# A change to a kernel

A Trainium2 kernel in raw Bass. Each change is traced through the code before it is run; then its result is given, and at the end why.

## The inputs

From the reference program:

~~~python
D_MODEL = 1024
BATCH = 1
SEQ = 256
DEPTH = 2
N_META = 16
N_HEADS = 16
N_KV_HEADS = 4
HEAD_DIM = 64
GROUP = N_HEADS // N_KV_HEADS
WINDOW = 128
BLOCK = 128
ATTN_SCALE = 1.0 / math.sqrt(HEAD_DIM)
Q_DIM = N_HEADS * HEAD_DIM
KV_DIM = N_KV_HEADS * HEAD_DIM
QKV_DIM = Q_DIM + 2 * KV_DIM
NEG_INF = -1e30
NUM_BUCKETS = 32
MAX_EXACT = NUM_BUCKETS // 2
MAX_DISTANCE = 128
RWKV_HEAD = 64
RWKV_HEADS = D_MODEL // RWKV_HEAD
D_DECAY_LORA = 64
D_AAA_LORA = 64
D_GATE_LORA = 160
GN_EPS = 64e-5
D_FF = int(round(8 * D_MODEL / 3 / 256)) * 256
N_EXPERTS = 8
TOP_K = 2
D_FF_EXPERT = 7 * D_MODEL // 2
ALPHA = (2 * DEPTH) ** 0.25
BETA = (8 * DEPTH) ** -0.25
LN_EPS = 1e-5
N_ATTN = (DEPTH + 1) // 2
N_RWKV = DEPTH // 2
kernel_name = "hybrid_swa_sink_rwkv7_moe_deepnorm"
~~~

The reference program's inputs, by name, type and shape:

~~~text
x: float32 [1, 256, 1024]
meta_tokens: float32 [16, 1024]
rel_bias: float32 [32, 16]
ln_mix_g: float32 [2, 1024]
ln_mix_b: float32 [2, 1024]
ln_ffn_g: float32 [2, 1024]
ln_ffn_b: float32 [2, 1024]
attn_w_qkv: float32 [1, 1024, 1536]
attn_b_qkv: float32 [1, 1536]
attn_sinks: float32 [1, 16]
attn_w_o: float32 [1, 1024, 1024]
rwkv_mu: float32 [1, 6, 1024]
rwkv_w0: float32 [1, 1024]
rwkv_w1: float32 [1, 1024, 64]
rwkv_w2: float32 [1, 64, 1024]
rwkv_a0: float32 [1, 1024]
rwkv_a1: float32 [1, 1024, 64]
rwkv_a2: float32 [1, 64, 1024]
rwkv_g1: float32 [1, 1024, 160]
rwkv_g2: float32 [1, 160, 1024]
rwkv_k_k: float32 [1, 1024]
rwkv_k_a: float32 [1, 1024]
rwkv_r_k: float32 [1, 16, 64]
rwkv_w_rkv: float32 [1, 3, 1024, 1024]
rwkv_lnx_g: float32 [1, 1024]
rwkv_lnx_b: float32 [1, 1024]
rwkv_w_o: float32 [1, 1024, 1024]
ffn_w_gu: float32 [1, 1024, 5632]
ffn_w_down: float32 [1, 2816, 1024]
moe_router: float32 [1, 1024, 8]
moe_w_gu: float32 [1, 8, 1024, 7168]
moe_w_down: float32 [1, 8, 3584, 1024]
~~~

## The kernel

This version passes the check below. Parts that the changes do not touch are left out, as marked.

~~~python
from contextlib import ExitStack
import numpy as np
import concourse.bass as bass
from concourse import mybir
from concourse.alu_op_type import AluOpType as ALU
F32, I32 = mybir.dt.float32, mybir.dt.int32
F32R = mybir.dt.float32r
ACT = mybir.ActivationFunctionType
AX = mybir.AxisListType
P = 128
D = 1024
KC = D // P
N_META, SEQ = 16, 256
# ... lines 14 to 16 left out
D_FF, D_FFE, EXPERTS = 2816, 3584, 8
# ... lines 18 to 106 left out
OUT_PIECE = D // QUADS
# ... lines 108 to 110 left out
BIG_EXPERT = BIG_GU + D_FFE * D // P // BIG
# ... lines 112 to 115 left out
CAP = 96
TOKENS = T - N_META
TT = TOKENS // P
PASSES = -(-TOKENS // CAP)
HALF = EXPERTS // 2 * CAP
JOBS = 2 * KC
X_BANK = [4, 5, 0, 1, 2, 3, 6, 7]
RT_LOGITS, RT_SEL, RT_EXP, RT_POS, RT_FLAG, RT_GATES = 1, 8, 10, 11, 13, 19
GN_NORMED, GN_SUM, GN_ROOT = 9, 17, 18
def gn_scaled(k):
    return GN_ROOT + (1 if k == 0 else 2 * k)
def gn_out(k):
    return GN_ROOT + (2 * k + 3 if k < KC - 1 else 2 * KC)
# ... lines 129 to 134 stand in the diff
BIG_SLOTS_AT, BIG_PUT, BIG_SCATTER = 0, 1, 1
BLK = 32
BLOCKS = CAP // BLK
MASKS = ["low2", "low2T", "upper_eq", "upper"] + [f"off{b}" for b in LEVELS] + ["eye64"]
def build(nc, A, OUT):
    ctx = ExitStack()
    with ctx:
        def sb(name, shape, dtype=F32):
            return ctx.enter_context(nc.sbuf_tensor(name, shape, dtype))
        def sem(name):
            return ctx.enter_context(nc.semaphore(name))
        ring = sb("ring", [P, SLOTS, TILES * P])
        h = sb("h", [P, KC, T])
        with nc.sbuf_tensor("z", [P, KC, T], F32) as z, nc.sbuf_tensor("sq", [P, KC, T], F32) as sq:
            pass
        z_r, sq_r = sb("z_rounded", [P, KC, T], F32R), sb("sq_rounded", [P, KC, T], F32R)
        rstd = sb("rstd", [P, T])
        eye = sb("eye", [P, P])
        ones_d = sb("ones_d", [P, P])
        same_head = sb("same_head", [P, P])
        mean_head = sb("mean_head", [P, P])
# ... lines 156 to 161 stand in the diff
            with ExitStack() as place:
                if start:
                    place.enter_context(nc.sbuf_tensor(f"before_{name}", [P, start], F32R))
# ... lines 165 to 170 stand in the diff
            v = memory[:, start:start + n]
            if len(shape) == 1:
                return v
# ... lines 174 to 186 left out
        def v_all(name, n=T):
            return vec[:, VCOL[name]:VCOL[name] + KC].unsqueeze(2).broadcast_to([P, KC, n])
# ... lines 189 to 254 left out
        x_all = sb("x_all", [P, KC, EXPERTS * CAP])
        hid_T = sb("hid_T", [P, GROUPS, BLOCKS, PIECE])
        hn_hi = sb("hn_hi", [P, TT, D], F32R)
        hn_lo = sb("hn_lo", [P, TT, D], F32R)
        ROWS_AT = KC * EXPERTS * CAP + GROUPS * BLOCKS * PIECE
        WORK_AT = ROWS_AT + 2 * TT * D
        experts = sb("experts", [P, ARENA - WORK_AT - 4 * TILES * P])
        w_hi = sb("w_hi", [P, 2, TILES * P], F32R)
        w_lo = sb("w_lo", [P, 2, TILES * P], F32R)
        put = sb("put", [P, EXPERTS, TOKENS], F32R)
        gates_hl = sb("gates_split", [P, TT, 2, EXPERTS], F32R)
        ones = sb("ones", [P, P])
        taken = [0]
        def next_of(*shape):
            taken[0] += int(np.prod(shape))
            return carve(taken[0] - int(np.prod(shape)), *shape, memory=experts)
        hid = next_of(BLOCKS, PIECE)
        y_rows = next_of(D)
        logits_T = y_rows[0:EXPERTS, 0:TOKENS]
        router = next_of(KC, EXPERTS)
        lg = next_of(TT, EXPERTS)
        cmp_a = next_of(TT, EXPERTS, EXPERTS)
        cmp_b = next_of(TT, EXPERTS, EXPERTS)
        before = next_of(EXPERTS, EXPERTS)
        sel = next_of(TT, EXPERTS)
        ex = next_of(TT, EXPERTS)
        top = next_of(TT)
        gates = next_of(TT, EXPERTS)
# ... lines 283 to 288 stand in the diff
        BIG_AT = ARENA - IN_ARENA * BIG
        assert WORK_AT + taken[0] <= BIG_AT and IN_ROWS * BIG <= 2 * TT * D
# ... lines 291 to 297 left out
        pick = sq_flat[:, 0:TT * EXPERTS * CAP].rearrange("p (t e c) -> p t e c", t=TT, e=EXPERTS)
        z_rows = z[:, :, :].rearrange("p k t -> p (k t)")[:, 0:TT * D].rearrange("p (t d) -> p t d", t=TT)
        gb = h[:, :, :].rearrange("p k t -> p (k t)")[:, 0:2 * D].rearrange("p (i d) -> p i d", i=2)
        stats, mean_var = rstd[:, 0:24].rearrange("p (t c) -> p t c", t=TT), rstd[:, 24:28].rearrange("p (t c) -> p t c", t=TT)
        off_mean, warm = rstd[:, 28:30], rstd[:, 30:31]
# ... lines 303 to 308 stand in the diff
        first_part, first_hi = [sem(f"first_slab_part{i}") for i in range(3)], sem("first_slab_quarters_rounded")
        part_hi, part_lo = sem("slab_quarters_rounded"), sem("slab_quarters_split")
# ... lines 311 to 340 left out
        scattered = sem("expert_out_scattered")
        zsum = [sem(f"residual{i}_added") for i in range(4)]
        z_front = [sem(f"residual{i}_six_tiles_summed") for i in range(3)]
# ... lines 344 to 352 left out
        pads = sem("pads_cleared")
# ... lines 354 to 358 left out
        rt_pe, rt_dve, rt_act = sem("router_products"), sem("router_vector_steps"), sem("router_scalar_steps")
        picked = sem("picks_built")
        yn_rounded, yn_split = sem("expert_out_rounded"), sem("expert_out_split")
        last_out = sem("blocks_of_last_expert_out_in_psum")
        y_moved_a, y_moved_v = sem("out_rows_moved_by_scalar"), sem("out_rows_moved_by_vector")
        slots_ps, slots_kept = sem("slot_gates_in_psum"), sem("slot_gates_kept")
        put_ps, put_kept = sem("puts_in_psum"), sem("puts_kept")
# ... lines 366 to 371 stand in the diff
            return ((6, 7, 5)[b], 0) if last else (6 + b // 2, OUT_PIECE * (b % 2))
        def moved(j, b, last=False):
            bank, at = out_at(b, last)
            return (y_rows[BLK * b:BLK * (b + 1), OUT_PIECE * j:OUT_PIECE * (j + 1)],
# ... lines 376 to 378 left out
        def _(sp):
# ... lines 380 to 391 left out
            def more_slabs(first, last, used):
                whole = -(-first // SLOTS), last // SLOTS
                for n in range(first, SLOTS * whole[0]):
                    sp.wait_ge(used, n - SLOTS + 1)
                    sp.dma_start(ring[:, n % SLOTS, :], A["slabs"][n, :, :]).then_inc(loaded[n % SLOTS], 16)
                with sp.Fori(*whole) as i:
                    for j in range(SLOTS):
                        sp.wait_ge(used, SLOTS * i + (j - SLOTS + 1))
                        sp.dma_start(ring[:, j:j + 1, :],
                                     A["slabs"][bass.ds(SLOTS * i + j, 1), :, :].rearrange("s p c -> p s c"))\
# ... lines 402 to 406 left out
            def load_big(j, n):
                sp.dma_start(big[j].unsqueeze(1), A["moe"][bass.ds(n, 1), :, :].rearrange("s p c -> p s c"))\
# ... lines 409 to 422 left out
            sp.wait_ge(rt_dve, RT_FLAG)
# ... lines 424 to 434 left out
            sp.dma_start(gb[:, :, :], A["last_norm"].unsqueeze(0).broadcast_to([P, 2, D])).then_inc(s_last_norm, 16)
            for c in range(4):
                t, at = last_part(c)
                sp.wait_ge(last_out_set, c + 1)
                sp.dma_start(OUT[:, t, at], z_rows[:, t, at]).then_inc(s_out, 16)
            sp.wait_ge(s_out, 16 * 4)
        @block.gpsimd
        def _(pool):
            pool.dma_start(bv[0:1, :], A["b_v"]).then_inc(s_bv, 16)
            pool.dma_start(sinks[:, :], A["sinks"].broadcast_to([P, HEADS])).then_inc(s_sinks, 16)
# ... lines 445 to 460 left out
            for tile, row, source, first, n in V_ROWS:
                rows = v_tail if source == 4 else vn[:, source, :]
                pool.dma_start(vn[row:row + n, tile, :], rows[first:first + n, :]).then_inc(s_vrows, 16)
# ... lines 464 to 483 left out
            def sum_front(l):
                cols = columns_of(l)
                pool.wait_ge(zsum[l], 2)
                pool.tensor_tensor(out=sq[:, KC - 1, cols], in0=z[:, 0, cols], in1=z[:, 1, cols], op=ALU.add)\
                    .then_inc(z_front[l], 1)
                for m in range(2, FRONT):
                    pool.wait_ge(zsum[l], m + 1)
                    pool.wait_ge(z_front[l], m - 1)
                    pool.tensor_tensor(out=sq[:, KC - 1, cols], in0=sq[:, KC - 1, cols], in1=z[:, m, cols], op=ALU.add)\
                        .then_inc(z_front[l], 1)
# ... lines 494 to 503 left out
            for part, c, *level in order:
                n, q = tokens_of(c), c % 2
                def mask(name):
                    i = MASKS.index(name)
                    return masks[:, i:i + 1, 0:n].broadcast_to([P, KC // 2, n])
                if part == "first":
                    for g in range(2):
                        at = (slice(None), slice(4 * g, 4 * g + 4), slice(0, n))
                        pool.wait_ge(c_dve, DV["b_ra", c, 0, g])
                        pool.tensor_tensor(out=ttm[q][at], in0=ltm[q][at], in1=mask("low2T"), op=ALU.mult)\
                            .then_inc(c_pool, 1)
                    for g in range(2):
                        at = (slice(None), slice(4 * g, 4 * g + 4), slice(0, n))
                        pool.wait_ge(c_pool, PV["ttm0", c, 0, g])
                        pool.tensor_tensor(out=ttm[q][at], in0=ttm[q][at], in1=mask("eye64"), op=ALU.add)\
                            .then_inc(c_pool, 1)
                elif part == "level":
                    for g in range(2):
# ... lines 522 to 524 left out
                        pool.tensor_tensor(out=otm[len(levels_done) % 2][at], in0=ltm[q][at],
                                           in1=mask(f"off{LEVELS[level[0]]}"), op=ALU.mult).then_inc(c_pool, 1)
                    levels_done.append((c, level[0]))
                elif part == "x" and c:
                    at = (slice(None), slice(None), slice(START[c], START[c] + n))
                    pool.tensor_tensor(out=z[at], in0=r_[at], in1=k_[at], op=ALU.mult).then_inc(rk_steps, 1)
                    pool.wait_ge(rk_steps, c)
                    pool.tensor_tensor(out=z[at], in0=z[at], in1=v_all("r_k", n), op=ALU.mult).then_inc(rk_set, 1)
            for m in range(KC):
                pool.wait_ge(gn_dve, GN_NORMED + m)
                pool.tensor_tensor(out=gated_y[:, m, TEXT], in0=r_[:, m, TEXT], in1=g_[:, m, TEXT], op=ALU.mult)\
                    .then_inc(gn_pool, 1)
            sum_front(2)
            pool.wait_ge(slab_used, SL_O2 + 1)
            pool.dma_start(router[:, :, :], A["router"]).then_inc(s_router, 16)
# ... lines 540 to 545 stand in the diff
                def mm(out, w, x, start, stop):
                    return pe.matmul(out, x, w, start=start, stop=stop) if tokens_stay else \
                        pe.matmul(out, w, x, start=start, stop=stop)
# ... lines 549 to 580 left out
            def layer_norm(l):
                cols = columns_of(l)
                n = (cols.stop - cols.start) // 4
                if l < 3:
                    pe.wait_ge(z_front[l], FRONT - 1)
                    mm = pe.matmul(PS[:, 0, cols], ones_d[:, :], sq[:, KC - 1, cols], start=True, stop=False)
                    if l == 0:
                        mm.then_inc(gu_free, 2)
                    for k in range(FRONT, KC):
                        pe.wait_ge(zsum[l], k + 1)
# ... lines 591 to 980 left out
            pe.wait_ge(rt_dve, RT_LOGITS)
# ... lines 982 to 988 left out
            pe.wait_ge(rt_dve, RT_SEL)
            for t in range(TT):
                for i in range(t + 1):
                    mm = pe.matmul(PS[:, 7, EXPERTS * t:EXPERTS * (t + 1)], ones[:, :] if i < t else tri[:, :],
                                   sel[:, i, :], start=i == 0, stop=i == t)
            mm.then_inc(rt_pe, 1)
            for t in range(TT):
                mm = pe.matmul(PS[0:1, 6, 32:32 + EXPERTS], ones[:, 0:1], sel[:, t, :], start=t == 0, stop=t == TT - 1)
            mm.then_inc(rt_pe, 1)
            keep_clock(14, 5)
            def gather(o):
                def rows_of(j, rows, first):
                    half, k = divmod(j, KC)
                    for t in range(TT):
                        mm = pe.matmul(PS[:, X_BANK[j % 8], 0:HALF], rows[:, t, P * k:P * k + P],
                                       pick[:, t, 4 * half:4 * half + 4, :].rearrange("p e c -> p (e c)"),
                                       start=first and t == 0, stop=not first and t == TT - 1)
# ... lines 1006 to 1013 left out
                for j in range(2, JOBS):
# ... lines 1015 to 1018 left out
                    if j == 6:
                        pe.wait_ge(rt_dve, RT_FLAG)
                    if j >= 8:
# ... lines 1022 to 1043 stand in the diff
                    to = put[0:CAP, e, P * t:P * (t + 1)]
# ... lines 1045 to 1052 stand in the diff
                            mm = pe.matmul(out(j, b), x(b), piece, start=first(b), stop=last, skip_group_check=True)
                    return mm
                def quad(j):
                    return slice(BLK * j, BLK * (j + 1))
# ... lines 1057 to 1066 stand in the diff
                        pe.wait_ge(rows_set, GROUPS * q + 1)
                    for c in range(2):
                        k = 2 * (i % PH) + c
                        mm = pieces(lambda j, b: PS[quad(j), bank + b, 0:PIECE],
                                    lambda b: x_all[:, k, CAP * e + BLK * b:CAP * e + BLK * (b + 1)],
                                    [(j, w[:, PIECE * (QUADS * c + j):PIECE * (QUADS * c + j + 1)]) for j in range(QUADS)],
                                    lambda b: k == 0, k == KC - 1)
# ... lines 1074 to 1080 stand in the diff
                        tiles.setdefault(t, []).append((j, w[:, OUT_PIECE * x:OUT_PIECE * (x + 1)]))
                    for t, parts in tiles.items():
                        g, c = divmod(t, KT)
                        if c == 0 and parts[0][0] == 0:
                            pe.wait_ge(hidT_set, GROUPS * q + (g + 1))
                        mm = pieces(lambda j, b: PS[quad(j), out_at(b, by_block)[0],
                                                    out_at(b, by_block)[1]:out_at(b, by_block)[1] + OUT_PIECE],
                                    lambda b: hid_T[:, g, b, BLK * c:BLK * (c + 1)], parts,
                                    lambda b: t == 0 and out_at(b, by_block)[1] == 0, t == GROUPS * KT - 1, blocks)
# ... lines 1090 to 1093 left out
                for i in range(BIG_GU if by_block else BIG_EXPERT):
                    pe.wait_ge(big_loaded[i % BIG_SLOTS], 16 * BIG_EXPERT // BIG_SLOTS * q + 16 * (i // BIG_SLOTS + 1))
                    w = big[i % BIG_SLOTS]
# ... lines 1097 to 1106 stand in the diff
                    for b in range(BLOCKS):
                        for i in range(BIG_GU, BIG_EXPERT):
                            if b == 0:
# ... lines 1110 to 1113 left out
                                mm.then_inc(last_out, 1)
                            elif b == BLOCKS - 1:
                                mm.then_inc(big_used, 1)
# ... lines 1117 to 1130 stand in the diff
                    scatter(EXPERTS * i + (EXPERTS - 1), EXPERTS - 1, 0)
                    scatter(EXPERTS * i + (EXPERTS - 1), EXPERTS - 1, 1)
        @block.scalar
        def _(act):
            def round_slab(n):
# ... lines 1136 to 1139 left out
                act.activation(w_hi[:, n % 2, :], ring[:, n % SLOTS, :], ACT.Copy).then_inc(hi_set, 1)
            def round_quarter(n, i):
# ... lines 1142 to 1145 left out
                act.activation(quarter(w_hi[:, n % 2, :], i), quarter(ring[:, n % SLOTS, :], i), ACT.Copy)\
                   .then_inc(hi_set if i == 3 else part_hi, 1)
            def layer_norm(l):
                cols = columns_of(l)
                for k in range(KC):
                    act.wait_ge(ln_dve[l], k + 1)
                    act.activation(sq[:, k, cols], z[:, k, cols], ACT.Square).then_inc(ln_act[l], 1)
# ... lines 1153 to 1165 left out
            for k in range(KC):
                if k == 4:
                    act.wait_ge(s_h0_rest, 16)
                act.activation(sq_r[:, k, :], h[:, k, :], ACT.Copy).then_inc(h_hi_set, 1)
# ... lines 1170 to 1181 left out
            act.activation(kx_last[:, :, 0:17], kx[:, :, 0:17], ACT.Copy).then_inc(qkv_kept, 1)
            act.activation(kx_last[:, :, 17:KN_MAX], kx[:, :, 65:T + 1], ACT.Copy).then_inc(qkv_kept, 1)
# ... lines 1184 to 1201 left out
            def keep_out(w):
# ... lines 1203 to 1205 left out
                act.activation(o_hi[:, m:m + 2, q0:q0 + qn],
                               PS[:, 4 + w % 2, 0:2 * qn].rearrange("p (m q) -> p m q", m=2), ACT.Copy).then_inc(o_kept, 1)
# ... lines 1208 to 1236 left out
            def round_hidden(f):
                act.wait_ge(gu_free, f + 3)
                act.activation(dh_hi[:, f, :], dh[:, f % 2, :], ACT.Copy).then_inc(dense_hi, 1)
# ... lines 1240 to 1251 left out
            def round_mix(i, ks):
                for k in ks:
                    act.wait_ge(mixed, 24 + 8 * i + k + 1)
                    act.activation(mix_hi[i][:, k, :], mix[i][:, k, :], ACT.Copy).then_inc(mix_hi_set, 1)
# ... lines 1256 to 1260 left out
            act.activation(hidden[64:128, 0, :], PS[64:128, 2, 0:T], ACT.Copy).then_inc(l1_kept, 1)
# ... lines 1262 to 1269 left out
            for j in range(12):
# ... lines 1271 to 1273 left out
                if j < 8:
                    act.wait_ge(slab_used, n + 1)
                    for m in (2 * j % 8, 2 * j % 8 + 1):
                        act.activation((v_, k_)[j // 4][:, m, :], PS[:, m, 0:T], ACT.Copy).then_inc(rkv_kept, 1)
# ... lines 1278 to 1302 left out
            for part, c, *level in order:
# ... lines 1304 to 1312 left out
                for g in range(2):
# ... lines 1314 to 1316 left out
                    if part == "first":
                        out, rows = bk_nat[q][:, :, heads, :], PS[:, 2 + g, :].rearrange("p (k m t) -> p k m t", k=2, m=4)
                    elif part == "level":
                        out, rows = um[:, heads, 0:n], rows[:, :, 0:n]
                    elif part == "y":
# ... lines 1322 to 1324 left out
                    act.activation(out, rows, ACT.Copy).then_inc(c_act, 1)
# ... lines 1326 to 1330 left out
            assert kept == len(AV)
            for m in range(KC):
                act.wait_ge(gn_dve, GN_NORMED + m)
                act.activation(sq[:, m, TEXT], r_[:, m, TEXT], ACT.Square).then_inc(gn_act, 1)
# ... lines 1335 to 1337 left out
            for k in range(KC):
                act.wait_ge(gn_dve, gn_out(k))
                act.activation(out_hi[:, k, TEXT], r_[:, k, TEXT], ACT.Copy).then_inc(out_hi_set, 1)
# ... lines 1341 to 1343 left out
            def round_rows(o):
                for t in range(TT):
                    act.wait_ge(hn_ps, TT * o + (t + 1))
                    act.activation(hn_hi[:, t, :].rearrange("p (b c) -> p b c", b=2), PS[:, 2 * t:2 * t + 2, :],
                                   ACT.Copy).then_inc(hn_hi_set, 1)
            def keep_gathered(o):
                for j in range(0, JOBS, 2):
                    half, k = divmod(j, KC)
# ... lines 1352 to 1360 stand in the diff
                        act.activation(put[0:CAP, 4 * c:4 * c + 4, :].rearrange("p (b e) t -> p b (e t)", b=2),
                                       PS[0:CAP, 4 + 2 * c:6 + 2 * c, :], ACT.Copy).then_inc(put_kept, 1)
                for g in range(GROUPS):
                    act.wait_ge(big_used, BIG_EXPERT * q + 2 * PH * g + PH)
# ... lines 1365 to 1379 stand in the diff
                    if b < BLOCKS - 1:
                        a = act.activation(*moved(2, b, True), ACT.Copy)
                    if b:
                        a.then_inc(y_moved_a, 1)
                act.wait_ge(y_moved_a, 2 * q + 2)
                round_rows_out(q, EXPERTS - 1)
            def round_rows_out(q, e):
                gate = slot_gate[0:CAP, e:e + 1]
                for i in range(2):
                    at = slice(GROUP * i, GROUP * (i + 1))
                    act.wait_ge(y_moved_a, 2 * q + (i + 1))
                    act.wait_ge(y_moved_v, 2 * q + (i + 1))
                    act.activation(yn_hi[0:CAP, at], y_rows[0:CAP, at], ACT.Copy, scale=gate).then_inc(yn_rounded, 1)
            def scale_rows(t):
                act.wait_ge(hn_split, t + 1)
                return act.activation(z_rows[:, t, :].rearrange("p (b c) -> p b c", b=2), PS[:, 2 * t:2 * t + 2, :],
                                      ACT.Copy, scale=ALPHA)
            def last_norm():
                act.wait_ge(last_dve, LAST_SCALED - 4)
                act.activation(mean_var[:, :, 1], mean_var[:, :, 1], ACT.Sqrt).then_inc(last_act, 1)
                for c in range(1, 4):
                    t, at = last_part(c)
                    act.wait_ge(last_dve, LAST_SCALED - 1)
                    act.activation(z_rows[:, t, at], z_rows[:, t, at], ACT.Identity, bias=off_mean[:, t:t + 1],
                                   scale=mean_var[:, t, 1:2]).then_inc(last_act, 1)
            round_rows(0)
            act.wait_ge(rt_dve, RT_EXP)
            act.activation(ex[:, :, :], ex[:, :, :], ACT.Exp).then_inc(rt_act, 1)
            scale_rows(0).then_inc(z_rows_set, 1)
            act.wait_ge(rt_act, 1)
            act.activation(hid[:, 0, 0:1], ex[:, 0, 0:1], ACT.Sigmoid)
# ... lines 1411 to 1418 stand in the diff
                    round_rows(i)
                    keep_gathered(i)
                    for e in range(EXPERTS):
                        expert(i, EXPERTS * i + e, e)
                    round_last_out(i, EXPERTS * i + (EXPERTS - 1))
            last_norm()
        @block.vector
        def _(dve):
            class Steps:
                def __init__(self, s, n=0):
                    self.s, self.n = s, n
                def step(self, ins):
                    self.n = self.n + 1
                    ins.then_inc(self.s, 1)
                    dve.wait_ge(self.s, self.n)
                def mark(self, ins):
                    self.n = self.n + 1
                    ins.then_inc(self.s, 1)
            tt = lambda o, a, b, op=ALU.mult: dve.tensor_tensor(out=o, in0=a, in1=b, op=op)
            def split_slab(n):
# ... lines 1439 to 1441 left out
                tt(w_lo[:, n % 2, :], ring[:, n % SLOTS, :], w_hi[:, n % 2, :].bitcast(F32), ALU.subtract)\
                    .then_inc(slab_taken, 1)
            def left(lo, x, hi, wait, value, done):
                dve.wait_ge(wait, value)
                tt(lo, x, hi.bitcast(F32), ALU.subtract).then_inc(done, 1)
            def residual(l, base, chunks, cols=slice(0, T), first_bank=0):
                slabs = KC * chunks // TILES
                for n in range(slabs):
                    dve.wait_ge(slab_used, base + n + 1)
                    for m in range(KC):
                        if (chunks * (m + 1) - 1) // TILES == n:
                            dve.scalar_tensor_tensor(out=z[:, m, cols], in0=h[:, m, cols], scalar=ALPHA,
                                                     in1=PS[:, (m + first_bank) % 8, cols],
                                                     op0=ALU.mult, op1=ALU.add).then_inc(zsum[l], 1)
                    if base + n + 2 < SL_MOE and n < slabs - 1:
                        split_slab(base + n + 2)
            def layer_norm(l):
                s = Steps(ln_dve[l])
                dve.wait_ge(ln_pe[l], 1)
                dve.wait_ge(zsum[l], 8 if l < 3 else 4 * EXPERTS + 1)
# ... lines 1462 to 1479 left out
            def split_normed(k):
                dve.wait_ge(h_hi_set, KC + k + 1)
                dve.wait_ge(ln_dve[0], 11 + k)
                dve.scalar_tensor_tensor(out=h_lo[:, k, :], in0=z[:, k, :], scalar=v_of("b0", k),
                                         in1=h_hi[:, k, :].bitcast(F32), op0=ALU.add, op1=ALU.subtract).then_inc(h_split, 1)
# ... lines 1485 to 1505 left out
            def split_out(w):
                t, m = UNITS[2 * w]
                q0, qn, kn = Q_TILES[t]
                left(o_lo[:, m:m + 2, q0:q0 + qn], PS[:, 4 + w % 2, 0:2 * qn].rearrange("p (m q) -> p m q", m=2),
                     o_hi[:, m:m + 2, q0:q0 + qn], o_kept, w + 1, o_split)
            dve.wait_ge(s_sinks, 16)
            for t, (q0, qn, kn) in enumerate(Q_TILES):
                dve.tensor_copy(bias_of(t)[0:qn, :, 0:1], sinks[0:qn, :].unsqueeze(2)).then_inc(s_sink_cols, 1)
# ... lines 1514 to 1539 left out
            for f in range(FT):
# ... lines 1541 to 1544 left out
                tt(gu[:, :], sg[:, :], PS[:, 2 * (f % 2), 0:T]).then_inc(dense_gate, 1)
                dve.wait_ge(dense_gate, f + 1)
                tt(dh[:, f % 2, :], gu[:, :], PS[:, 2 * (f % 2) + 1, 0:T]).then_inc(gu_free, 1)
# ... lines 1548 to 1558 left out
            def mixture(out, name, k):
                dve.scalar_tensor_tensor(out=out[:, k, :], in0=z[:, k, :], scalar=v_of(name, k),
                                         in1=h[:, k, :], op0=ALU.mult, op1=ALU.add).then_inc(mixed, 1)
# ... lines 1562 to 1593 left out
            def keep_r(m):
                dve.wait_ge(pre_act, PRE_A["e1"])
                dve.memset(r_[:, m, 0:N_META], 0.0)
                tt(r_[:, m, TEXT], PS[:, R_BANK[m], TEXT], e1[:, m, TEXT]).then_inc(r_kept, 1)
# ... lines 1598 to 1676 left out
            def step(ins):
                ins.then_inc(c_dve, 1)
                steps.append(ins)
# ... lines 1680 to 1685 left out
            for part, c, *level in order:
# ... lines 1687 to 1691 left out
                def one(g, product, out, a, b=None, op=ALU.mult, width=n):
                    def half(x):
# ... lines 1694 to 1780 left out
            s.step(tt(cmp_a[:, :, :, :], cmp_a[:, :, :, :], cmp_b[:, :, :, :], ALU.add))
            s.step(dve.tensor_reduce(out=sel[:, :, :], in_=cmp_a[:, :, :, :], axis=AX.X, op=ALU.add))
            s.step(dve.tensor_scalar(sel[:, :, :], sel[:, :, :], 2.0, None, ALU.is_lt))
            assert s.n == RT_SEL
            two = [P, TT, EXPERTS]
            s.step(dve.tensor_reduce(out=top[:, :], in_=lg[:, :, :], axis=AX.X, op=ALU.max))
            s.step(tt(ex[:, :, :], lg[:, :, :], top[:, :].unsqueeze(2).broadcast_to(two), ALU.subtract))
            assert s.n == RT_EXP
            def split_rows(o, t):
                dve.wait_ge(hn_hi_set, TT * o + (t + 1))
                two_banks = lambda x: x.rearrange("p (b c) -> p b c", b=2)
                tt(two_banks(hn_lo[:, t, :]), PS[:, 2 * t:2 * t + 2, :], two_banks(hn_hi[:, t, :]).bitcast(F32),
                   ALU.subtract).then_inc(hn_split, 1)
            def build_picks(first, half):
                four = [P, TT, EXPERTS // 2, CAP]
                at = slice(4 * half, 4 * half + 4)
                tt(pick[:, :, at, :], first.unsqueeze(1).unsqueeze(1).broadcast_to(four),
                   place[:, :, at].unsqueeze(3).broadcast_to(four), ALU.is_equal).then_inc(picked, 1)
            def keep_gathered(o):
                for j in range(1, JOBS, 2):
                    half, k = divmod(j, KC)
                    dve.wait_ge(x_ps, JOBS * o + (j + 1))
                    dve.tensor_copy(x_all[:, k, HALF * half:HALF * (half + 1)], PS[:, X_BANK[j % 8], 0:HALF])\
# ... lines 1804 to 1806 left out
            s.step(dve.scalar_tensor_tensor(out=place[:, :, :], in0=PS[:, 7, 0:TT * EXPERTS].rearrange("p (t e) -> p t e", t=TT),
                                            scalar=1.0, in1=sel[:, :, :], op0=ALU.add, op1=ALU.mult))
            assert s.n == RT_POS
            build_picks(numbers[:, 0:CAP], 0)
            split_rows(0, 1)
            dve.wait_ge(rt_pe, 4)
            s.step(dve.tensor_reduce(out=most[0:1, :], in_=PS[0:1, 6, 32:32 + EXPERTS], axis=AX.X, op=ALU.max))
            s.step(dve.tensor_scalar(flag[0:1, :], most[0:1, :], CAP + 1.0, None, ALU.is_ge))
            assert s.n == RT_FLAG
            build_picks(numbers[:, 0:CAP], 1)
            dve.wait_ge(rt_act, 1)
            s.step(tt(gates[:, :, :], ex[:, :, :], sel[:, :, :]))
            s.step(dve.tensor_reduce(out=top[:, :], in_=gates[:, :, :], axis=AX.X, op=ALU.add))
            s.step(dve.reciprocal(top[:, :], top[:, :]))
            s.step(tt(gates[:, :, :], gates[:, :, :], top[:, :].unsqueeze(2).broadcast_to(two)))
# ... lines 1822 to 1842 stand in the diff
                    if b == BLOCKS - 1:
                        y.then_inc(y_moved_v, 1)
                    y = dve.tensor_copy(*moved(3, b, True))
                dve.tensor_copy(*moved(2, BLOCKS - 1, True)).then_inc(y_moved_v, 1)
                split_rows_out(q, EXPERTS - 1)
# ... lines 1848 to 1869 stand in the diff
                    dve.wait_ge(gate_used, GROUPS * q + (g + 1))
                    dve.wait_ge(big_used, BIG_EXPERT * q + 2 * PH * (g + 1))
                    tt(hid, hid, PS[:, 3:3 + BLOCKS, 0:PIECE]).then_inc(rows_set, 1)
# ... lines 1873 to 1883 stand in the diff
                    add_out(EXPERTS * i - 1, 1)
                    split_rows(i, 0)
                    split_rows(i, 1)
                    build_picks(numbers[:, bass.ds(CAP * i, CAP)], 0)
                    build_picks(numbers[:, bass.ds(CAP * i, CAP)], 1)
                    keep_gathered(i)
# ... lines 1890 to 1899 stand in the diff
                for t in range(TT):
                    dve.wait_ge(last_dve, 4 * half + t + 1)
                    ins = dve.bn_stats(out=stats[:, t, 6 * half:6 * half + 6], in_=z_rows[:, t, GROUP * half:GROUP * (half + 1)])
                    if half and t:
                        s.step(ins)
                    else:
                        s.mark(ins)
            for t in range(TT):
                ins = dve.bn_aggr(out=mean_var[:, t, :], in_=stats[:, t, :])
                if t:
                    s.step(ins)
                else:
                    s.mark(ins)
            s.step(dve.tensor_scalar(mean_var[:, :, 1], mean_var[:, :, 1], LN_EPS, None, ALU.add))
            dve.wait_ge(s_last_norm, 16)
            first_rows, first_at = z_rows[:, 0, 0:GROUP], slice(0, GROUP)
            s.mark(dve.scalar_tensor_tensor(out=first_rows, in0=first_rows, scalar=mean_var[:, 0, 0:1], in1=gb[:, 0, first_at],
                                            op0=ALU.subtract, op1=ALU.mult))
            dve.wait_ge(last_act, 1)
            s.step(dve.reciprocal(mean_var[:, :, 1], mean_var[:, :, 1]))
            s.step(dve.scalar_tensor_tensor(out=off_mean, in0=mean_var[:, :, 0], scalar=-1.0, in1=mean_var[:, :, 1],
                                            op0=ALU.mult, op1=ALU.mult))
            assert s.n == LAST_SCALED - 1
            dve.scalar_tensor_tensor(out=first_rows, in0=first_rows, scalar=mean_var[:, 0, 1:2], in1=gb[:, 1, first_at],
                                     op0=ALU.mult, op1=ALU.add).then_inc(last_out_set, 1)
            for c in range(1, 4):
                t, at = last_part(c)
                dve.wait_ge(last_act, c + 1)
                s.step(tt(z_rows[:, t, at], z_rows[:, t, at], gb[:, 0, at]))
                tt(z_rows[:, t, at], z_rows[:, t, at], gb[:, 1, at], ALU.add).then_inc(last_out_set, 1)
# ... lines 1930 to 1946 left out
def constants():
# ... lines 1948 to 1956 left out
    same = (i[:, None] // 64 == i[None, :] // 64).astype(np.float32)
# ... lines 1958 to 1964 left out
    before = np.broadcast_to((np.arange(8)[None, :] < np.arange(8)[:, None]).astype(np.float32), (P, 8, 8))
# ... lines 1966 to 2029 left out
~~~

## The check

Each version is built for the chip and then run in the instruction-level simulator with its race detector on. The run must end, and the outputs must be finite and agree with the reference within bounds. A version can fail by a data race, a semaphore race, a deadlock, NaN or inf, wrong values, a read of memory that it has not written, or a refusal by the build. The simulator fills memory that was never written with NaN and refuses most reads of bytes that still belong to an earlier tile.

## Change 1, to the kernel above

~~~diff
--- before.py
+++ after.py
@@ -129,6 +129,8 @@
 LN_READY = 10
 LAST_SCALED = 15
 FRONT = 6
+LAST = EXPERTS - 1
+RT_ROWS = RT_GATES + 21
 ARENA = 28800
 SPARE = 2496
 NORM_BANK = [4, 4, 0, 4]
@@ -156,6 +158,7 @@
         vec = sb("vec", [P, N_VEC])
         wc = sb("wc", [P, KC, N_CH])
         flag = ctx.enter_context(nc.sbuf_tensor("flag", [P, 1], I32))
+        row_index = sb("row_index", [P, 2 * TT], I32)
         with nc.sbuf_tensor("arena", [P, ARENA], F32) as arena, nc.sbuf_tensor("spare", [P, SPARE], F32) as spare:
             pass
         def rounded(name, start, shape):
@@ -165,6 +168,7 @@
                 return place.enter_context(nc.sbuf_tensor(name, shape, F32R))
         PS = ctx.enter_context(nc.psum_tensor("PS", [P, 8, 512], F32))
         scratch = nc.dram_tensor("bias_lines", (HEADS, 2 * LINE), F32, kind="Internal").ap()
+        expert_rows = nc.dram_tensor("expert_rows", (1 + LAST * CAP, D), F32, kind="Internal").ap()
         def carve(start, *shape, memory=arena):
             n = int(np.prod(shape))
             assert start + n <= memory.shape[1], (start, shape)
@@ -283,6 +287,8 @@
         place = next_of(TT, EXPERTS)
         slot_gate = next_of(EXPERTS)
         most = next_of(1)
+        row_gate = next_of(2, TT)
+        row_of = next_of(2, TT)
         places = next_of(PASSES * CAP + P)
         numbers = places[:, 0:PASSES * CAP]
         tri = places[:, PASSES * CAP:PASSES * CAP + P]
@@ -303,6 +309,7 @@
         def last_part(c):
             return c % TT, slice(GROUP * (c // TT), GROUP * (c // TT + 1))
         yn_hi, yn_lo = sq_flat[:, 0:D], sq_flat[:, D:2 * D]
+        fetched = sq[:, :, :].rearrange("p k t -> p (k t)")[:, 0:TT * D].rearrange("p (t d) -> p t d", t=TT)
         loaded = [sem(f"slab_loaded{j}") for j in range(SLOTS)]
         hi_set, slab_taken = sem("slab_rounded"), sem("slab_split")
         hi_free, slab_used = sem("rounded_weights_used"), sem("slab_multiplied")
@@ -366,6 +373,8 @@
         s_out = sem("out_stored")
         z_rows_set = sem("scaled_rows_of_tokens_set")
         s_last_norm = sem("last_norm_rows_loaded")
+        no_row, s_rows_out = sem("row_of_zeros_set"), sem("expert_rows_stored")
+        s_fetched, rows_added = sem("expert_rows_fetched"), sem("expert_rows_added")
         last_dve, last_act = sem("last_norm_vector_steps"), sem("last_norm_scalar_steps")
         last_out_set = sem("last_norm_parts_out")
         def out_at(b, last):
@@ -540,6 +549,24 @@
             pool.dma_start(before[:, :, :], A["before"]).then_inc(s_router, 16)
             pool.dma_start(places, A["places"][:, 0:PASSES * CAP + P]).then_inc(s_router, 16)
             pool.dma_start(ones[:, :], A["places"][:, PASSES * CAP + P:]).then_inc(s_router, 16)
+            pool.wait_ge(z_front[2], FRONT - 1)
+            pool.memset(y_rows[CAP:CAP + 1, :], 0.0).then_inc(no_row, 1)
+            pool.wait_ge(no_row, 1)
+            pool.dma_start(expert_rows[0:1, :], y_rows[CAP:CAP + 1, :]).then_inc(s_rows_out, 16)
+            for e in range(LAST):
+                pool.wait_ge(y_moved_a, 2 * e + 2)
+                pool.wait_ge(y_moved_v, 2 * e + 2)
+                pool.dma_start(expert_rows[1 + CAP * e:1 + CAP * (e + 1), :], y_rows[0:CAP, :]).then_inc(s_rows_out, 16)
+            pool.wait_ge(s_rows_out, 16 * (LAST + 1))
+            pool.wait_ge(rt_dve, RT_ROWS)
+            pool.wait_ge(put_ps, 1)
+            for i in range(2):
+                if i:
+                    pool.wait_ge(rows_added, TT)
+                for t in range(TT):
+                    pool.indirect_dma_start(out=fetched[:, t, :], out_offset=None, in_=expert_rows,
+                                            in_offset=bass.IndirectOffsetOnAxis(ap=row_index[:, TT * i + t:TT * i + t + 1], axis=0))\
+                        .then_inc(s_fetched, 16)
         @block.tensor
         def _(pe):
             def products(n, b, width, pieces, tokens_stay=False, before=None, whole=True):
@@ -1022,22 +1049,22 @@
                         pe.wait_ge(x_kept_v if j % 2 else x_kept_a, KC * o + (j // 2 - 3))
                     rows_of(j, hn_hi, True)
                     rows_of(j, hn_lo, False).then_inc(x_ps, 1)
-            def gates_of_slots(o):
+            def gates_of_slots(o, first):
                 pe.wait_ge(rt_dve, RT_GATES)
-                for e in range(EXPERTS):
+                for e in range(first, EXPERTS):
                     for t in range(TT):
                         mm = pe.matmul(PS[0:CAP, 4, 2 * EXPERTS * e:2 * EXPERTS * (e + 1)], pick[:, t, e, :],
                                        gates_hl[:, t, :, :].rearrange("p i e -> p (i e)"), start=t == 0, stop=t == TT - 1)
                 mm.then_inc(slots_ps, 1)
-            def slots_to_tokens(o):
+            def slots_to_tokens(o, first):
                 pe.wait_ge(slots_kept, o + 1)
-                for e in range(EXPERTS):
+                for e in range(first, EXPERTS):
                     for t in range(TT):
                         mm = pe.transpose(PS[0:CAP, 4 + e // 2, TOKENS * (e % 2) + P * t:TOKENS * (e % 2) + P * (t + 1)],
                                           pick[:, t, e, :].bitcast(F32), eye[:, :])
                 mm.then_inc(put_ps, 1)
             def scatter(q, e, part):
-                pe.wait_ge(yn_split, 2 * q + (part + 1))
+                pe.wait_ge(yn_split, 2 * q + (part + 1 - 2 * LAST))
                 bank = 4 + 2 * part
                 at = slice(GROUP * part, GROUP * (part + 1))
                 for t in range(TT):
@@ -1045,8 +1072,8 @@
                     pe.matmul(PS[:, bank + t, :], to, yn_hi[0:CAP, at], start=True, stop=False)
                     mm = pe.matmul(PS[:, bank + t, :], to, yn_lo[0:CAP, at], start=False, stop=True)
                 mm.then_inc(scattered, 1)
-            def expert(o, q, e):
-                by_block = e == EXPERTS - 1
+            def expert(o, q, e, stored=False):
+                by_block = e == LAST
                 def pieces(out, x, w, first, last, blocks=range(BLOCKS)):
                     for b in blocks:
                         for j, piece in w:
@@ -1057,10 +1084,10 @@
                 def gate_or_up(i, w):
                     phase, bank = i // PH, 3 * (i // PH % 2)
                     if i == PH:
-                        if e:
-                            pe.wait_ge(zsum[3], 4 * q - 2)
-                        else:
+                        if not e:
                             pe.wait_ge(put_kept, 2 * o + 2)
+                        elif not stored:
+                            pe.wait_ge(zsum[3], 4 * q - (2 + 4 * LAST))
                     if i % PH == 0 and phase == 2:
                         pe.wait_ge(gate_used, GROUPS * q + 1)
                     if i % PH == 0 and phase == 3:
@@ -1074,7 +1101,11 @@
                     return mm
                 def down(i, w, blocks=range(BLOCKS)):
                     if i == 0 and e and 0 in blocks:
-                        pe.wait_ge(zsum[3], 4 * q)
+                        if stored:
+                            pe.wait_ge(y_moved_a, 2 * q)
+                            pe.wait_ge(y_moved_v, 2 * q)
+                        else:
+                            pe.wait_ge(zsum[3], 4 * q - 4 * LAST)
                     first, tiles = BIG // OUT_PIECE * i, {}
                     for x in range(BIG // OUT_PIECE):
                         t, j = divmod(first + x, QUADS)
@@ -1097,10 +1128,10 @@
                     (gate_or_up(i, w) if i < BIG_GU else down(i - BIG_GU, w)).then_inc(big_used, 1)
                     if e == 0:
                         if i == BIG_SLOTS_AT:
-                            gates_of_slots(o)
+                            gates_of_slots(o, LAST if stored else 0)
                         if i == BIG_PUT:
-                            slots_to_tokens(o)
-                    elif i == BIG_SCATTER:
+                            slots_to_tokens(o, LAST if stored else 0)
+                    elif i == BIG_SCATTER and not stored:
                         scatter(q - 1, e - 1, 0)
                         scatter(q - 1, e - 1, 1)
                 if by_block:
@@ -1117,14 +1148,14 @@
                     keep_clock(14, 0).then_inc(big_used, 1)
             gather(0)
             for e in range(EXPERTS):
-                expert(0, e, e)
+                expert(0, e, e, stored=True)
             scatter(EXPERTS - 1, EXPERTS - 1, 0)
             scatter(EXPERTS - 1, EXPERTS - 1, 1)
             with pe.If(pe.value_load(flag[0:1, 0:1]) > 0):
                 with pe.Fori(1, PASSES) as i:
                     tokens_to_rows(0)
                     tokens_to_rows(1)
-                    pe.wait_ge(zsum[3], 4 * EXPERTS * i)
+                    pe.wait_ge(zsum[3], 4 * EXPERTS * i - 4 * LAST)
                     gather(i)
                     for e in range(EXPERTS):
                         expert(i, EXPERTS * i + e, e)
@@ -1352,9 +1383,15 @@
                     act.wait_ge(x_ps, JOBS * o + (j + 1))
                     act.activation(x_all[:, k, HALF * half:HALF * (half + 1)], PS[:, X_BANK[j % 8], 0:HALF],
                                    ACT.Copy).then_inc(x_kept_a, 1)
-            def expert(o, q, e):
-                if e:
-                    round_out(q - 1, e - 1)
+            def expert(o, q, e, stored=False):
+                if e and stored:
+                    move_out(q - 1, e)
+                elif e:
+                    move_out(q - 1)
+                    round_rows_out(q - 1, e - 1)
+                elif stored:
+                    act.wait_ge(put_ps, 1)
+                    act.activation(put[0:CAP, LAST, :], PS[0:CAP, 7, TOKENS:2 * TOKENS], ACT.Copy).then_inc(put_kept, 2)
                 else:
                     act.wait_ge(put_ps, o + 1)
                     for c in range(2):
@@ -1365,15 +1402,19 @@
                     if e or g:
                         act.wait_ge(hidT_set, GROUPS * q + g)
                     act.activation(hid, PS[:, 0:BLOCKS, 0:PIECE], ACT.Sigmoid).then_inc(gated, 1)
-            def round_out(q, e):
+            def move_out(q, stored=0):
                 act.wait_ge(big_used, BIG_EXPERT * q + BIG_EXPERT)
+                if stored:
+                    act.wait_ge(s_rows_out, 16 * stored)
                 for j in (0, 2):
                     for b in range(BLOCKS):
                         a = act.activation(*moved(j, b), ACT.Copy)
                     a.then_inc(y_moved_a, 1)
-                round_rows_out(q, e)
-            def round_last_out(o, q):
+            def round_last_out(o, q, stored=False):
                 act.activation(warm, warm, ACT.Sqrt)
+                if stored:
+                    act.wait_ge(s_rows_out, 16 * (LAST + 1))
+                    act.wait_ge(rows_added, 2 * TT)
                 for b in range(BLOCKS):
                     act.wait_ge(last_out, BLOCKS * o + (b + 1))
                     a = act.activation(*moved(0, b, True), ACT.Copy)
@@ -1411,8 +1452,8 @@
             scale_rows(1).then_inc(z_rows_set, 1)
             keep_gathered(0)
             for e in range(EXPERTS):
-                expert(0, e, e)
-            round_last_out(0, EXPERTS - 1)
+                expert(0, e, e, stored=True)
+            round_last_out(0, LAST, stored=True)
             act.wait_ge(rt_dve, RT_FLAG)
             with act.If(act.value_load(flag[0:1, 0:1]) > 0):
                 with act.Fori(1, PASSES) as i:
@@ -1822,21 +1863,48 @@
             s.step(dve.tensor_copy(gates_hl[:, :, 0, :], gates[:, :, :]))
             s.step(tt(gates_hl[:, :, 1, :], gates[:, :, :], gates_hl[:, :, 0, :].bitcast(F32), ALU.subtract))
             assert s.n == RT_GATES
-            def keep_slot_gates(o):
+            def keep_slot_gates(o, first):
                 dve.wait_ge(slots_ps, o + 1)
                 at = 2 * EXPERTS + 1
-                dve.tensor_copy(slot_gate[0:CAP, :], PS[0:CAP, 4, 0:at * EXPERTS - EXPERTS:at]).then_inc(pads, 1)
+                dve.tensor_copy(slot_gate[0:CAP, first:], PS[0:CAP, 4, at * first:at * EXPERTS - EXPERTS:at]).then_inc(pads, 1)
                 dve.wait_ge(pads, o + 1)
-                tt(slot_gate[0:CAP, :], slot_gate[0:CAP, :], PS[0:CAP, 4, EXPERTS:at * EXPERTS:at], ALU.add)\
-                    .then_inc(slots_kept, 1)
-            def split_out(q, e):
+                tt(slot_gate[0:CAP, first:], slot_gate[0:CAP, first:],
+                   PS[0:CAP, 4, EXPERTS + at * first:at * EXPERTS:at], ALU.add).then_inc(slots_kept, 1)
+            def move_out(q, stored=0):
                 dve.wait_ge(big_used, BIG_EXPERT * q + BIG_EXPERT)
+                if stored:
+                    dve.wait_ge(s_rows_out, 16 * stored)
                 for j in (1, 3):
                     for b in range(BLOCKS):
                         y = dve.tensor_copy(*moved(j, b))
                     y.then_inc(y_moved_v, 1)
-                split_rows_out(q, e)
-            def split_last_out(o, q):
+            def find_rows(s):
+                w = LAST
+                inside, at = cmp_a[:, :, 0, 0:w], cmp_a[:, :, 1, 0:w]
+                s.step(dve.scalar_tensor_tensor(out=inside, in0=place[:, :, 0:w], scalar=float(CAP), in1=sel[:, :, 0:w],
+                                                op0=ALU.is_le, op1=ALU.mult))
+                for e in range(w):
+                    s.mark(dve.tensor_scalar(cmp_a[:, :, 1, e], place[:, :, e], float(CAP * e), None, ALU.add))
+                dve.wait_ge(s.s, s.n)
+                s.step(tt(at, at, inside))
+                s.step(dve.tensor_reduce(out=row_of[:, 0, :], in_=at, axis=AX.X, op=ALU.max))
+                s.step(dve.tensor_reduce(out=row_of[:, 1, :], in_=at, axis=AX.X, op=ALU.add))
+                s.step(tt(row_of[:, 1, :], row_of[:, 1, :], row_of[:, 0, :], ALU.subtract))
+                s.step(dve.tensor_copy(row_index[:, :], row_of[:, :, :].rearrange("p i t -> p (i t)")))
+                for i in range(2):
+                    same = cmp_a[:, :, 2 + i, 0:w]
+                    s.step(tt(same, at, row_of[:, i, :].unsqueeze(2).broadcast_to([P, TT, w]), ALU.is_equal))
+                    s.step(tt(same, same, inside))
+                    s.step(tt(same, same, gates[:, :, 0:w]))
+                    s.step(dve.tensor_reduce(out=row_gate[:, i, :], in_=same, axis=AX.X, op=ALU.add))
+            def add_rows(i):
+                dve.wait_ge(s_fetched, 16 * TT * (i + 1))
+                for t in range(TT):
+                    dve.scalar_tensor_tensor(out=z_rows[:, t, :], in0=fetched[:, t, :], scalar=row_gate[:, i, t:t + 1],
+                                             in1=z_rows[:, t, :], op0=ALU.mult, op1=ALU.add).then_inc(rows_added, 1)
+            def split_last_out(o, q, stored=False):
+                if stored:
+                    dve.wait_ge(s_rows_out, 16 * (LAST + 1))
                 for b in range(BLOCKS):
                     dve.wait_ge(last_out, BLOCKS * o + (b + 1))
                     y = dve.tensor_copy(*moved(1, b, True))
@@ -1848,22 +1916,25 @@
             def split_rows_out(q, e):
                 for i in range(2):
                     at = slice(GROUP * i, GROUP * (i + 1))
-                    dve.wait_ge(yn_rounded, 2 * q + (i + 1))
+                    dve.wait_ge(yn_rounded, 2 * q + (i + 1 - 2 * LAST))
                     dve.scalar_tensor_tensor(out=yn_lo[0:CAP, at], in0=y_rows[0:CAP, at], scalar=slot_gate[0:CAP, e:e + 1],
                                              in1=yn_hi[0:CAP, at].bitcast(F32), op0=ALU.mult, op1=ALU.subtract)\
                        .then_inc(yn_split, 1)
             def add_out(q, part):
-                dve.wait_ge(scattered, 2 * q + (part + 1))
+                dve.wait_ge(scattered, 2 * q + (part + 1 - 2 * LAST))
                 for t in range(TT):
                     at = z_rows[:, t, GROUP * part:GROUP * (part + 1)]
                     tt(at, at, PS[:, 4 + 2 * part + t, :], ALU.add).then_inc(zsum[3], 1)
-            def expert(o, q, e):
-                if e:
-                    split_out(q - 1, e - 1)
+            def expert(o, q, e, stored=False):
+                if e and stored:
+                    move_out(q - 1, e)
+                elif e:
+                    move_out(q - 1)
+                    split_rows_out(q - 1, e - 1)
                     add_out(q - 1, 0)
                     add_out(q - 1, 1)
                 else:
-                    keep_slot_gates(o)
+                    keep_slot_gates(o, LAST if stored else 0)
                 for g in range(GROUPS):
                     dve.wait_ge(gated, GROUPS * q + (g + 1))
                     tt(hid, hid, PS[:, 0:BLOCKS, 0:PIECE]).then_inc(gate_used, 1)
@@ -1873,11 +1944,16 @@
                     dve.wait_ge(rows_set, GROUPS * q + (g + 1))
                     dve.transpose(hid_T[:, g, :, :].rearrange("p b c -> p (b c)"), hid.rearrange("p b c -> p (b c)"))\
                        .then_inc(hidT_set, 1)
+                    if e == 0 and g == 0 and stored:
+                        find_rows(s)
+                        assert s.n == RT_ROWS
+                    if e == LAST and stored:
+                        add_rows(g)
             keep_gathered(0)
             dve.wait_ge(z_rows_set, TT)
             for e in range(EXPERTS):
-                expert(0, e, e)
-            split_last_out(0, EXPERTS - 1)
+                expert(0, e, e, stored=True)
+            split_last_out(0, LAST, stored=True)
             with dve.If(dve.value_load(flag[0:1, 0:1]) > 0):
                 with dve.Fori(1, PASSES) as i:
                     add_out(EXPERTS * i - 1, 0)
@@ -1890,10 +1966,10 @@
                     for e in range(EXPERTS):
                         expert(i, EXPERTS * i + e, e)
                     split_last_out(i, EXPERTS * i + (EXPERTS - 1))
-                dve.wait_ge(scattered, 2 * EXPERTS * PASSES)
+                dve.wait_ge(scattered, 2 * EXPERTS * PASSES - 2 * LAST)
             s = Steps(last_dve)
             for half in range(2):
-                dve.wait_ge(scattered, 2 * (EXPERTS - 1) + (half + 1))
+                dve.wait_ge(scattered, half + 1)
                 for t in range(TT):
                     at = z_rows[:, t, GROUP * half:GROUP * (half + 1)]
                     s.mark(tt(at, at, PS[:, 4 + 2 * half + t, :], ALU.add))
~~~

### Trace

1. Hunks in order.
 - Constants `LAST` = 7 and `RT_ROWS`. `row_index` is [P,4] I32; `expert_rows` is 673 x 1024 in DRAM; `row_gate` and `row_of` add 8 columns.
 - `fetched` is a view of `sq`. Four semaphores are new: `no_row`, `s_rows_out`, `s_fetched`, `rows_added`.
 - Pool: a zero row, seven stores of `y_rows`, four indirect gathers.
 - PE: slot gates and put only from expert 7 in the first pass, no scatter for experts 0..6, rebased waits.
 - Scalar: `move_out`, the single put copy, extra waits in `round_last_out`.
 - Vector: partial `keep_slot_gates`, `move_out`, `find_rows`, `add_rows`, rebased waits, and `scattered` at `half + 1`.

2. Does `find_rows` take 21 steps? `inside` is 1 and the marks are 7. Then come the mask product, max, sum, subtraction and index copy, 5 in all. Each of two `same` rounds takes 4, so 8. The total is 21, and `RT_ROWS = RT_GATES + 21` agrees. The seven marks are independent and are followed by `dve.wait_ge(s.s, s.n)` before `at` is read. Every other dependent pair has a step's wait between it.

3. Are the indices right? `place` is position plus one for a chosen expert and zero otherwise, if `tri` is strict; the printed flag test `CAP + 1` on counts fits that. Expert 0 gives 1..96 and expert 6 gives 577..672, matching stores to `1 + CAP*e`. Overflowed or unchosen entries become 0, the zero row. With one inside expert, `row_of[:,1]` = 0. The equality then holds only where `inside` is 0, so the gate is 0. Values below 673 are exact in fp32, and the copy to I32 is exact. Column `TT*i+t` matches the flattened (i t).

4. Who writes every gathered DRAM row? Row 0 comes from the memset of partition 96 after `no_row`. Rows 1..672 come from seven stores. Pool waits for `s_rows_out` at 128, which is all eight completions of 16. The Trainium skill's DMA page says only the full increment means landed, and that an earlier count can be filled by a later DMA. The total admits no other fill here.

5. Can the intermediate counts be met wrongly? Move for expert 1 waits 16. The store of expert 0 is issued only after `y_moved_a` and `y_moved_v` reach 2, and both movers have passed 16 first. So 16 is the zero row alone. Expert 2's move waits 32, the store of expert 0. Expert 7's move of expert 6 waits 112, the store of expert 5. The last-out code waits 128. Each overwrite of `y_rows[0:96]` follows the read of the previous rows.

6. Is the memset safe against the former occupant of `y_rows` at partition 96? It follows `slab_used` at `SL_O2 + 1` and `z_front[2]` at 5, which implies six residual tiles. The carves of that earlier phase are left out, so an overlap cannot be shown. The adjacent `router` columns are loaded at an even earlier point. Printed later writers, `logits_T` and `moved`, stay in partitions 0..95.

7. Does `fetched` collide with `pick` or `yn_hi`? Both live in the same `sq` bytes: `pick` 0..1535, `yn` 0..2047, `fetched` 0..2047. Pool waits for `put_ps` at 1, and PE's last first-pass read of `pick` is those transposes, with the gate products before them. The second gather waits for `rows_added` at 2. Scalar writes `yn_hi` only after `rows_added` reaches 4, and Vector writes `yn_lo` after `yn_rounded`. All overlaps are ordered.

8. `add_rows(0)` waits 32 and `add_rows(1)` waits 64. The second pair of gathers starts only after the first two adds, so the second read of `z_rows` is ordered after the first write even without a same-engine shortcut. The final `tt` on `z_rows` waits for `scattered`, reached through PE, `yn_split`, `yn_rounded` and `rows_added` at 4. The same chain covers `add_out` in the loop.

9. PSUM after the scatters go. Expert q's down waits for both `y_moved` at 2q. Two increments per engine per expert give exactly that, so banks 6 and 7 are read before the new start. Gate or up phase 1 writes banks 3..5 without the former wait. The previous expert's down waited for `hidT_set` at 2q, which follows `rows_set`, the last read of those banks. For expert 7, block 2 goes to bank 5, closed by the same `hidT_set` wait of its own. For expert 0, `put_kept` at 2 comes from the single copy that increments by 2, and it precedes writes to banks 4 and 7.

10. Slices with `first` = 7: high column 119 in 119:128:17 and low column 127 in 127:136:17, one element each. PE wrote columns 112..127 of bank 4, so both are present. Transposes for expert 7 go to bank 7, columns 256..511, exactly what Scalar copies into `put[0:CAP, LAST, :]`. The later passes call with 0 and refill every slot gate and all of `put`.

11. Rebased counts. First-pass scatter q = 7 waits `yn_split` 1 and 2. `yn_rounded` gives 1 and 2, `scattered` 1 and 2. Pass 1 begins with `zsum[3]` at 32 - 28 = 4, given by two `add_out` calls for q = 7. At q = 9, phase 1 waits 36 - 30 = 6 and down waits 8, matching `add_out(8, 0)` then `add_out(8, 1)`. After the loop, 48 - 14 = 34 equals 2 + 16 + 16. The loop's put wait at o = 1 is 4, from 2 + 2.

12. Is there a cycle? Scalar's last-out waits for `rows_added` 4. This needs Vector's expert 7, groups 0 and 1, and Pool's gathers, which need expert 6 moved at the start of expert 7. Scalar has already issued both sigmoids of expert 7 by then. Vector's add after group 0 delays group 1 only until Pool's stores end, and nothing in those waits on group 1. No cycle forms.

13. Legality. Pool touches SBUF and DRAM only, and the indirect DMA is on GpSimd, as the Trainium skill's DMA page requires. The gather's destination rows are distinct. The `experts` carve grows by 8 fp32 columns and `row_index` by 16 bytes, both small. The left-out wait before the load of `gb` is unchanged and cannot be judged.

14. Weighing: the counts agree on first, middle and last trips, and no printed line yields a fault. The riskiest accesses are the gathers into `fetched` over `pick` and `yn_hi`, closed by `put_ps` and `pool.wait_ge(rows_added, TT)` and by Scalar's `rows_added` wait at 4. What stays open is the early memset over unseen carves. The forecast is that the version passes.

Verdict before the run: it passes the check (chance of passing: 80 in 100).

### Result

The version passed the check. It also gave the right result on a Trainium2 chip.

## Why change 1 passed

A near version failed with a data race:

~~~text
RaceCondition: Single-core race (core 0)
WRITE(spare) without proper synchronization with prior op WRITE(w_lo) which is DVE instruction #15, but this WRITE is only synchronized with DVE instructions through #13. The current op is SDMA packets on SWDGE queue 0 (qPoolDynamic) engines 0,1,2,3,4,5,6,7,8,9,10,11,12,13,14,15 (#19 on engine 0).
Prior Instruction I-20007 : DVE TensorTensor wait:S[slab_multiplied]>=2 out=[dt.float32r@w_lo_set+2048:[[4096, 128], [1, 2048]]] in=[dt.float32@ring_set+6144:[[14336, 128], [1, 2048]], dt.float32@w_hi_set+2048:[[4096, 128], [1, 2048]]] op=AluOpType.subtract  update:S[slab_split]++1
[cut]
~~~

From that version to this one:

~~~diff
--- before.py
+++ after.py
@@ -159,4 +159,5 @@
         wc = sb("wc", [P, KC, N_CH])
         flag = ctx.enter_context(nc.sbuf_tensor("flag", [P, 1], I32))
+        row_index = sb("row_index", [P, 2 * TT], I32)
         with nc.sbuf_tensor("arena", [P, ARENA], F32) as arena, nc.sbuf_tensor("spare", [P, SPARE], F32) as spare:
             pass
@@ -169,5 +170,4 @@
         scratch = nc.dram_tensor("bias_lines", (HEADS, 2 * LINE), F32, kind="Internal").ap()
         expert_rows = nc.dram_tensor("expert_rows", (1 + LAST * CAP, D), F32, kind="Internal").ap()
-        row_index = sb("row_index", [P, 2 * TT], I32)
         def carve(start, *shape, memory=arena):
             n = int(np.prod(shape))
@@ -550,4 +550,5 @@
             pool.dma_start(places, A["places"][:, 0:PASSES * CAP + P]).then_inc(s_router, 16)
             pool.dma_start(ones[:, :], A["places"][:, PASSES * CAP + P:]).then_inc(s_router, 16)
+            pool.wait_ge(z_front[2], FRONT - 1)
             pool.memset(y_rows[CAP:CAP + 1, :], 0.0).then_inc(no_row, 1)
             pool.wait_ge(no_row, 1)
~~~

The easiest place to break was where `row_index` is allocated. The code reserves `arena` and `spare` in a `with` whose body is `pass`. Later `sb` buffers (`x_all`, `hid_T`, `hn_hi`, `hn_lo`, `experts`, `w_hi`, `w_lo`) fill `arena` again. `experts` is sized `ARENA - WORK_AT - 4 * TILES * P`, so `w_lo` ends exactly where `arena` ends. This version has `row_index = sb("row_index", [P, 2 * TT], I32)` before that `with`, so it moves the base of both layouts alike.

In the near version that line stood after the release. It then took the first bytes of `arena` and pushed each later `sb` buffer up, by at least its own 16 bytes per partition, so the end of `w_lo` lay in `spare`. The message shows this. The prior op writes `w_lo_set+2048` for 2048 elements, the slot that reaches the end of `w_lo`. The current op is a Pool-queue DMA writing `spare`, ordered with DVE only through #13, while the write is #15. Which `pool.dma_start` it is, the message does not say.

The rule comes from the code: buffers that reuse a released region and are sized to end exactly where it ends must start at its base, or the last one runs past that end. The added `pool.wait_ge(z_front[2], FRONT - 1)` also differs, but the message does not involve it. Its own need was not run.

The trace in hindsight. The forecast was right, but no step tested the placement that the near version got wrong. Step 13 dealt with `row_index` by size only ("by 16 bytes, both small"), and those 16 bytes in the wrong place suffice for the race. Step 14 is false in "The riskiest accesses are the gathers into `fetched`": the near run failed on the `w_lo`/`spare` overlay. Step 12 is false in "only until Pool's stores end": `add_rows(0)` waits for `s_fetched` at 32, so both first gathers must land too; still no cycle. The other counts hold on recount: 21 steps, rows 577 to 672, waits 16, 32, 112 and 128, `zsum[3]` 4, 6 and 8, `scattered` 34. Step 6 rested on left-out carves and step 3 on `tri`; the pass settles both for the simulator, and the chip gave the right result.

To carry over. When a change adds an SBUF allocation to a kernel that releases a region and refills it with overlaid buffers, check whether the new line stands before or after the release, and add up where the last overlaid buffer ends.
